# A change to a kernel

A Trainium2 kernel in Tile. Each change is traced through the code before it is run; then its result is given, and at the end why.

## The inputs

From the reference program:

~~~python
D_MODEL = 1024
BATCH = 1
SEQ = 256
DEPTH = 1
CHUNK = 64
PLE_DIM = 256
EPS = 1e-6
D_SGU = 1024
SGU_BLOCK = 128
SGU_HEADS = 8
SGU_HEAD_DIM = D_SGU // SGU_HEADS
D_CONV = 1024
CONV_WIDTH = 31
D_POOL = 1024
POOL_WINDOWS = (2, 4, 8, 16)
POOL_GROUPS = len(POOL_WINDOWS)
POOL_GROUP_DIM = D_POOL // POOL_GROUPS
N_BRANCH = 3
D_IN = 2 * D_SGU + 2 * D_CONV + D_POOL + N_BRANCH * D_MODEL
SPLITS = (2 * D_SGU, 2 * D_SGU + 2 * D_CONV, 2 * D_SGU + 2 * D_CONV + D_POOL)
D_FF = -(-8 * D_MODEL // (3 * 256)) * 256
DEPTH_2 = 2
N_MIXERS = 2
N_RET_LAYERS = (DEPTH_2 + 1) // 2
N_MLA_LAYERS = DEPTH_2 // 2
DN_ALPHA = (2.0 * DEPTH_2) ** 0.25
DN_BETA = (8.0 * DEPTH_2) ** -0.25
LN_EPS = 1e-5
ROPE_BASE = 10000.0
RET_HEADS = 4
RET_DK = D_MODEL // RET_HEADS
RET_DV = 2 * RET_DK
RET_HK = RET_HEADS * RET_DK
RET_HV = RET_HEADS * RET_DV
RET_IN = 2 * RET_HK + 2 * RET_HV
RET_CHUNK = 128
MLA_HEADS = 8
MLA_NOPE = 128
MLA_ROPE = 64
MLA_VDIM = 128
MLA_Q_RANK = 384
def setup_inputs(seed=0):
    out = dict(first_inputs(seed))
    for name, value in second_inputs(seed + 1).items():
        if name != "x":
            out[name + "_2"] = value
    return out
def setup_inputs(seed=0):
    import zlib
    import numpy as np
    out = dict(_drawn_inputs(seed))
    spreads = {}
    factors = {'g_sgu_v': 3.093,
     'b_sgu_v': 7.964,
     'b_dw': 3.241,
     'b_conv_ln': 7.104,
     'ret_gn_g_2': 8.0,
     'ret_gn_b_2': 8.0,
     'mla_q_norm_2': 8.0,
     'mla_kv_norm_2': 8.0,
     'peer_u_2': 2.939}
    for name, (base, spread) in spreads.items():
        noise = np.random.default_rng([zlib.crc32(name.encode()), seed]).standard_normal(out[name].shape)
        drawn = base * np.exp(spread * noise) if base else spread * noise
        out[name] = __import__('jax').numpy.asarray(drawn.astype(out[name].dtype))
    for name, factor in factors.items():
        out[name] = (out[name] * factor).astype(out[name].dtype)
    return out
~~~

## The kernel

This version passes the check below. Parts that the changes do not touch are left out, as marked.

~~~python
import math
from contextlib import ExitStack
import numpy as np
import concourse.bass as bass
import concourse.tile as tile
from concourse import mybir
from concourse._compat import with_exitstack
F32 = mybir.dt.float32
F32R = mybir.dt.float32r
F16 = mybir.dt.float16
I32 = mybir.dt.int32
U32 = mybir.dt.uint32
# ... lines 13 to 15 left out
P = 128
T = 256
D = 1024
KD = D // P
# ... lines 20 to 31 left out
    ("p_q0", 16, 1024), ("p_u0", 128, 1024), ("p_v0", 128, 1024),
    ("m_in", 8, 704), ("m_uqr", 3, 512), ("m_uqn", 3, 1024), ("m_kn", 2, 1024),
    ("m_v", 2, 1024), ("m_o", 8, 1024),
    ("p_q1", 16, 1024), ("p_u1", 128, 1024), ("p_v1", 128, 1024),
]
VECS = [
    ("g_mix_pre", 8), ("w_dw", 8 * CONV_W), ("b_dw", 8), ("g_conv", 8), ("b_conv", 8),
    ("s_pool", 8), ("g_ffn_pre", 8), ("gn_g", 16), ("gn_b", 16), ("q_norm", 3), ("kv_norm", 2),
    ("lm_g0", 8), ("lm_b0", 8), ("lf_g0", 8), ("lf_b0", 8), ("lm_g1", 8), ("lm_b1", 8),
    ("lgd", 8), ("g_mix_post", 8), ("g_ffn_post", 8), ("g_sv", 8), ("b_sv", 8),
]
VOFF = {}
_o = 0
for _n, _c in VECS:
    VOFF[_n] = _o
    _o += _c
NVEC = _o
CSTS = [("ident", 128), ("ones", 128), ("alphai", 128), ("invf", 1),
        ("invf64", 32)]
COFF = {}
_o = 0
for _n, _c in CSTS:
    COFF[_n] = _o
    _o += _c
NCST = _o
TWO_PI = 2.0 * math.pi
C1 = float(np.float32(6.28125))
C2 = float(np.float32(0.0019350051879882812))
C3 = float(np.float32(TWO_PI - C1 - C2))
MAGIC = float(1.5 * 2.0 ** 23)
F4 = {("w_gate", i) for i in range(1, 22, 2)}
AHEAD = 2
BUD = {"w_conv": 1.25, "w_pin": 1.5, "w_u": 1.5, "w_v": 1.5, "w_gate": 2.4, "w_sgo": 0.9, "w_pgr": 0.0, "w_po": 0.9}
RAW = 4
MB = (0.6, 3.0)
F3 = 2
LK = 1
WRM = 24
WR0 = 17
HS = {"p_q0": 3, "p_q1": 3}
HA = (5,)
RSCH = ((1, 0, (0, 1, 2)), (2, 4, (4, 5, 6)), (3, 8, (8, 9, 10)))
SK = 6
GH = 1
@with_exitstack
def fused_kernel(ctx: ExitStack, tc: tile.TileContext, a: dict, out: bass.AP):
    nc = tc.nc
    ctx.enter_context(tc.manual_schedule())
    const = ctx.enter_context(tc.tile_pool(name="const", bufs=1))
    keep = ctx.enter_context(tc.tile_pool(name="keep", bufs=1))
    wst = ctx.enter_context(tc.tile_pool(name="wst", bufs=1))
    sm = ctx.enter_context(tc.tile_pool(name="sm", bufs=2))
    dram = ctx.enter_context(tc.tile_pool(name="dram", bufs=2, space=bass.MemoryType.DRAM))
    ps_big = ctx.enter_context(tc.tile_pool(name="ps_big", bufs=1, space=bass.MemoryType.PSUM))
    ps_mm = ctx.enter_context(tc.tile_pool(name="ps_mm", bufs=2, space=bass.MemoryType.PSUM))
    ps_ax = ctx.enter_context(tc.tile_pool(name="ps_ax", bufs=2, space=bass.MemoryType.PSUM))
    cst = const.tile([P, NCST], F32, name="cst")
    vec = const.tile([P, NVEC], F32, name="vec")
# ... lines 90 to 96 stand in the diff
    def C(name, n=None):
        o = COFF[name]
        return cst[:, o:o + (n or dict(CSTS)[name])]
    def V(name, k):
        o = VOFF[name] + k
        return vec[:, o:o + 1]
    ident = C("ident")
    ones = C("ones")
    units = [(n, i, c) for n, cnt, c in PLAN for i in range(cnt)]
    raws, his, splits = {}, {}, {}
    st = {"dma": 0, "hi": 0, "split": 0, "use": 0, "credit": 0.0}
    bg = []
    def issue_dma(limit):
        while st["dma"] < min(limit, len(units)):
            j = st["dma"]
            n, i, c = units[j]
            r = wst.tile([P, 1024], F32, tag="raw", name=f"raw{j}", bufs=RAW)
            nc.sync.dma_start(out=r[:, :c], in_=a[n][i])
            raws[j] = r
            st["dma"] += 1
    def issue_hi(limit):
        while st["hi"] < min(limit, len(units)):
            j = st["hi"]
            issue_dma(j + 1)
            n, i, c = units[j]
            if (n, i) not in F4:
                hi = wst.tile([P, 1024], F32R, tag="whi", name=f"whi{j}", bufs=AHEAD + 1)
                nc.scalar.activation(out=hi[:, :c], in_=raws[j][:, :c], func=AF.Copy)
                his[j] = hi
            st["hi"] += 1
    def issue_split(limit):
        while st["split"] < min(limit, len(units)):
            j = st["split"]
            issue_hi(j + 1)
            n, i, c = units[j]
            r = raws.pop(j)
            if (n, i) in F4:
                splits[j] = (r,)
            else:
                hi = his.pop(j)
                lo = wst.tile([P, 1024], F32R, tag="wlo", name=f"wlo{j}", bufs=AHEAD + 1)
                nc.vector.tensor_tensor(out=lo[:, :c], in0=r[:, :c], in1=hi[:, :c].bitcast(F32), op=ALU.subtract)
                splits[j] = (hi, lo)
            st["split"] += 1
            issue_dma(j + 1 + RAW)
    def pump(budget):
        if not bg:
            return
        st["credit"] = min(st["credit"] + budget, 2.0)
        i = 0
        while st["credit"] > 0 and i < len(bg):
            try:
                c = next(bg[i])
            except StopIteration:
                bg.pop(i)
                continue
            if c is None:
                i += 1
            else:
                st["credit"] -= c
    def drain_bg(*gens):
        gens = list(gens or bg)
        while gens:
            for g in list(gens):
                try:
                    next(g)
                except StopIteration:
                    gens.remove(g)
                    if g in bg:
# ... lines 166 to 181 left out
    def mm3(ps, w, x, start, stop):
        nc.tensor.matmul(ps, w[0], x[0], start=start, stop=False, skip_group_check=True)
        nc.tensor.matmul(ps, w[0], x[1], start=False, stop=False, skip_group_check=True)
        nc.tensor.matmul(ps, w[1], x[0], start=False, stop=stop, skip_group_check=True)
    def steps(stages, n):
        for t in range(n + len(stages) - 1):
            for i, f in enumerate(stages):
                if 0 <= t - i < n:
                    f(t - i)
            yield
    def lin_fm(name, xhl, nk, nf, evac, k0=0, budget=0.0, head=0, produce=None, post=None, i0=0, f_base=0, x32=None):
        def x_of(k):
            return xhl[:, 0, k0 + k, :], xhl[:, 1, k0 + k, :]
        if head:
            ws = [take(name, i0 + i) for i in range(head)]
            pss = [bank(i)[:, :T] for i in range(head)]
            stages = produce if isinstance(produce, list) else [produce] if produce else []
            pipe = steps(stages, nk)
            for _ in range(len(stages) + 1 if stages else 0):
                next(pipe)
            for k in range(nk):
                next(pipe, None)
                s = slice(k * P, (k + 1) * P)
                for i in range(head):
                    if len(ws[i]) == 1:
                        nc.tensor.matmul(pss[i], ws[i][0][:, s], x32[:, k0 + k, :], start=(k == 0), stop=(k == nk - 1), skip_group_check=True)
                    else:
                        mm3(pss[i], (ws[i][0][:, s], ws[i][1][:, s]), x_of(k), k == 0, k == nk - 1)
                if post:
                    post(k)
                if k == HS.get(name, nk - 1):
                    run_ahead(1)
            if post:
                post(None)
        w = None
        for f in range(head, nf):
            ps = ps_mm.tile([P, 512], F32, tag="mm", name="lps")
            for k in range(nk):
                t = f * nk + k
                if t % 8 == 0:
                    w = weight(name, i0 + t // 8, budget)
                s = slice((t % 8) * P, (t % 8 + 1) * P)
                if len(w) == 1:
                    nc.tensor.matmul(ps[:, :T], w[0][:, s], x32[:, k0 + k, :], start=(k == 0), stop=(k == nk - 1), skip_group_check=True)
                else:
                    mm3(ps[:, :T], (w[0][:, s], w[1][:, s]), x_of(k), k == 0, k == nk - 1)
                if t % 8 == 7:
                    issue_hi(st["use"] + 1 + AHEAD)
            if head and f == head:
                if post:
                    post(-1)
                for i in range(head):
                    evac(f_base + i, pss[i])
            evac(f_base + f, ps[:, :T])
    def tm_half(w, ps, o, xh, xl, ncol, first, last):
        n = min(512, ncol - o)
        nc.tensor.matmul(ps[:, :n], xh, w[0][:, o:o + n], start=first, stop=False, skip_group_check=True)
        nc.tensor.matmul(ps[:, :n], xh, w[1][:, o:o + n], start=False, stop=False, skip_group_check=True)
# ... lines 240 to 247 stand in the diff
        for k in range(nk):
            w = take(name, i0 + k) if k < lead else weight(name, i0 + k, budget)
            if each:
                each(k)
            if mid and k == nk - 2:
                mid(psb)
            if after and k == nk - 1:
                table_ready()
            for b in range(2):
                xs = x_of(k, b)
                for h, ps in enumerate(psb[b]):
                    tm_half(w, ps, 512 * h, *xs, ncol, k == 0, k == nk - 1)
        if after:
            after(psb)
        if warm:
            keep_warm(warm)
        return psb
    def of_fm(xhl, k0=0):
        return lambda k, b: (xhl[:, 0, k0 + k, b * P:(b + 1) * P], xhl[:, 1, k0 + k, b * P:(b + 1) * P])
    def split_to(hi, lo, y):
        nc.scalar.activation(out=hi, in_=y, func=AF.Copy)
        nc.vector.tensor_tensor(out=lo, in0=y, in1=hi.bitcast(F32), op=ALU.subtract)
    def small(tag, n, dt=F32):
        return sm.tile([P, 8], dt, tag=tag, name=tag)[:, :n]
    def rstd_of(x, n):
        y, t = small("ry", n), small("rt", n)
        nc.vector.tensor_scalar(out=y.bitcast(I32), in0=x.bitcast(I32), scalar1=-0.5, scalar2=0x5F3759DF, op0=ALU.mult, op1=ALU.add)
        for _ in range(3):
            nc.vector.scalar_tensor_tensor(out=t, in0=y, scalar=-0.5, in1=y, op0=ALU.mult, op1=ALU.mult)
            nc.vector.tensor_tensor(out=t, in0=t, in1=x, op=ALU.mult)
            nc.vector.scalar_tensor_tensor(out=y, in0=t, scalar=1.5, in1=y, op0=ALU.add, op1=ALU.mult)
        return y
    nc.vector.memset(eps_t[:, 0:1], EPS1)
    nc.vector.memset(eps_t[:, 1:2], EPS2)
    def table_ready(func=AF.Sqrt):
        nc.scalar.activation(out=small("rt", 1), in_=eps_t[:, 0:1], func=func)
    def rstd_root(v, scale, eps, ahead=False):
        s, x = small("nm", 2), small("rx", 2)
        i = 0 if eps == EPS1 else 1
        nc.scalar.activation(out=s, in_=v, func=AF.Sqrt, scale=scale, bias=eps_t[:, i:i + 1])
        nc.vector.tensor_scalar(out=x, in0=v, scalar1=scale, scalar2=eps, op0=ALU.mult, op1=ALU.add)
        if ahead and GH:
            issue_hi(st["use"] + 3)
        return recip_root(s, x, 2)
    def recip_root(s, x, n):
        y, t = small("ry", n), small("rt", n)
        nc.vector.reciprocal(out=y, in_=s)
        nc.vector.scalar_tensor_tensor(out=t, in0=y, scalar=-0.5, in1=y, op0=ALU.mult, op1=ALU.mult)
        nc.vector.tensor_tensor(out=t, in0=t, in1=x, op=ALU.mult)
        nc.vector.scalar_tensor_tensor(out=y, in0=t, scalar=1.5, in1=y, op0=ALU.add, op1=ALU.mult)
        return y
    def ln_coeffs(rows, eps, root=False, ahead=False):
        return coeffs_of(ln_stats(rows), eps, root, ahead)
    def ln_stats(rows):
        bs = sm.tile([P, 2, 2, 6], F32, tag="bs", name="bs")
        mv = sm.tile([P, 2, 2], F32, tag="mv", name="mv")
        for b in range(2):
            for i, c in enumerate(rows[b]):
                nc.vector.bn_stats(out=bs[:, b, i, :], in_=c)
        for b in range(2):
            nc.vector.bn_aggr(out=mv[:, b, :], in_=bs[:, b, :len(rows[b]), :])
        return mv
    def coeffs_of(mv, eps, root=False, ahead=False):
        x, nm = small("rx", 2), small("nm", 2)
        if root:
            r = rstd_root(mv[:, :, 1], 1.0, eps, ahead)
        else:
            nc.vector.tensor_scalar(out=x, in0=mv[:, :, 1], scalar1=eps, scalar2=None, op0=ALU.add)
            r = rstd_of(x, 2)
        nc.vector.scalar_tensor_tensor(out=nm, in0=mv[:, :, 0], scalar=-1.0, in1=r, op0=ALU.mult, op1=ALU.mult)
        return r, nm
    def rms_coeff(rows, n, eps, junk):
        ss, x = sm.tile([P, 2, 2], F32, tag="ss", name="ss"), small("rx2", 2)
        for b in range(2):
            for i, c in enumerate(rows[b]):
                nc.scalar.activation(out=junk[:, :c.shape[-1]], in_=c, func=AF.Square, accum_out=ss[:, i, b:b + 1])
        if len(rows[0]) == 2:
            nc.vector.tensor_tensor(out=x, in0=ss[:, 0, :], in1=ss[:, 1, :], op=ALU.add)
        else:
            x = ss[:, 0, :]
        return rstd_root(x, 1.0 / n, eps, ahead=True)
    def transposes(src, k, ps):
        for b in range(2):
            nc.tensor.transpose(ps[:, b * P:(b + 1) * P], src[:, b, k * P:(k + 1) * P], ident)
    def ax():
        return ps_ax.tile([P, 512], F32, tag="ax", name="ax")
    def diags(r, pool):
        dgs = []
        for b in range(2):
            dg = pool.tile([P, P], F32, tag="dg", name="dg", bufs=2)
            nc.vector.tensor_scalar(out=dg, in0=ident, scalar1=r[:, b:b + 1], scalar2=None, op0=ALU.mult)
            dgs.append(dg)
        return dgs
    def spread(dgs, dst):
        ps = ax()
        for b in range(2):
            nc.tensor.matmul(ps[:, b * P:(b + 1) * P], ones, dgs[b], start=True, stop=True, skip_group_check=True)
        nc.vector.tensor_copy(out=dst, in_=ps[:, :T])
    def add_alpha_h(psb, h):
        for k in range(KD):
            for b in range(2):
# ... lines 349 to 355 stand in the diff
        return d
    class LnTail:
        def __init__(self, y, g, b_, h, hl):
            self.y, self.g, self.b_, self.h, self.hl = y, g, b_, h, hl
        def after(self, psb):
            r, nm = ln_coeffs(psb, EPS2, root=True, ahead=True)
            for h in range(2):
                s_ = slice(512 * h, 512 * h + 512)
                nc.vector.tensor_scalar(out=self.y[:, 1, s_], in0=psb[1][h], scalar1=r[:, 1:2], scalar2=nm[:, 1:2], op0=ALU.mult, op1=ALU.add)
                nc.scalar.activation(out=self.y[:, 0, s_], in_=psb[0][h], func=AF.Identity, scale=r[:, 0:1], bias=nm[:, 0:1])
        def rows(self, k):
            ps = ax()
            transposes(self.y, k, ps)
            nc.scalar.activation(out=self.h[:, k, :], in_=ps[:, :T], func=AF.Identity, scale=V(self.g, k), bias=V(self.b_, k))
        def split(self, k):
            if k in HA:
                nc.scalar.activation(out=self.hl[:, 0, k, :], in_=self.h[:, k, :], func=AF.Copy)
            else:
                nc.vector.tensor_copy(out=self.hl[:, 0, k, :], in_=self.h[:, k, :])
            nc.vector.tensor_tensor(out=self.hl[:, 1, k, :], in0=self.h[:, k, :], in1=self.hl[:, 0, k, :].bitcast(F32), op=ALU.subtract)
    def sincos(ang, sn, cs, pool, n, c1=0.9, c2=1.2):
        k = pool.tile([P, n], F32, tag="sck", name="sck")
        nc.vector.tensor_scalar(out=k, in0=ang, scalar1=1.0 / TWO_PI, scalar2=None, op0=ALU.mult)
        nc.vector.tensor_scalar(out=k, in0=k, scalar1=MAGIC, scalar2=None, op0=ALU.add)
        nc.vector.tensor_scalar(out=k, in0=k, scalar1=-MAGIC, scalar2=None, op0=ALU.add)
        yield c1
        for c in (C1, C2, C3):
            nc.vector.scalar_tensor_tensor(out=ang, in0=k, scalar=-c, in1=ang, op0=ALU.mult, op1=ALU.add)
        yield c2
        nc.vector.tensor_scalar(out=ang, in0=ang, scalar1=float(np.float32(3.1415925)), scalar2=float(np.float32(-3.1415925)), op0=ALU.min, op1=ALU.max)
        yield None
        nc.scalar.activation(out=k, in_=ang, func=AF.Abs)
        nc.scalar.activation(out=sn, in_=ang, func=AF.Sin)
        yield None
        nc.vector.tensor_scalar(out=k, in0=k, scalar1=-1.0, scalar2=math.pi / 2, op0=ALU.mult, op1=ALU.add)
        yield None
        nc.scalar.activation(out=cs, in_=k, func=AF.Sin)
        yield None
    TB = ExitStack()
    tb = TB.enter_context(tc.tile_pool(name="tb", bufs=1))
    sn = tb.tile([P, T], F32, name="sn")
    cs = tb.tile([P, T], F32, name="cs")
    B1 = ExitStack()
    b1 = B1.enter_context(tc.tile_pool(name="b1", bufs=1))
    xT = b1.tile([P, KD, T], F32, tag="xT", name="xT")
    bA = b1.tile([P, T], F32, tag="bA", name="bA")
    MX = ExitStack()
    mx = MX.enter_context(tc.tile_pool(name="mx", bufs=1))
    gates = mx.tile([P, 24, T], F32, tag="gates", name="gates")
    SG = ExitStack()
    for i in range(4):
        nc.sync.dma_start(out=xT[:, 2 * i:2 * i + 2, :], in_=a["xT"][:, 2 * i:2 * i + 2, :])
    nc.sync.dma_start(out=cst, in_=a["cst"])
    issue_dma(1)
    nc.sync.dma_start(out=vec, in_=a["vec"])
    issue_dma(RAW)
    nc.sync.dma_start(out=io, in_=a["io"])
# ... lines 413 to 416 left out
    def sq_mm(sq, k, ssp):
        for b in range(2):
            nc.tensor.matmul(ssp[:, b:b + 1], sq[:, b * P:(b + 1) * P], ones[:, 0:1], start=(k == 0 and b == 0), stop=(k == KD - 1),
                             skip_group_check=True)
# ... lines 421 to 433 left out
    for k in range(2):
        for b in range(2):
            nc.tensor.matmul(ssp[:, b:b + 1], gates[:, k, b * P:(b + 1) * P], ones[:, 0:1], start=(k == 0 and b == 0), stop=(k == 1),
                             skip_group_check=True)
# ... lines 438 to 441 left out
    hl = new_hl()
    hn32 = mx.tile([P, KD, T], F32, tag="hn32", name="hn32")
    def pr_x(k):
        nc.vector.scalar_tensor_tensor(out=hn32[:, k, :], in0=xT[:, k, :], scalar=V("g_mix_pre", k), in1=bA, op0=ALU.mult, op1=ALU.mult)
        nc.scalar.activation(out=hl[:, 0, k, :], in_=hn32[:, k, :], func=AF.Copy)
    def pr_x2(k):
        nc.vector.tensor_tensor(out=hl[:, 1, k, :], in0=hn32[:, k, :], in1=hl[:, 0, k, :].bitcast(F32), op=ALU.subtract)
# ... lines 449 to 452 left out
    held = {}
# ... lines 454 to 505 left out
    lin_fm("w_conv", hl, KD, 16, ev_conv, head=2, produce=[pr_x, pr_x2], budget=BUD["w_conv"], x32=hn32)
# ... lines 507 to 516 left out
    psb = lin_tm("w_pin", of_fm(hl), KD, budget=BUD["w_pin"])
    for b in range(2):
        for o in (0, 512):
            nc.scalar.activation(out=pin[:, b, o:o + 512], in_=psb[b][o // 512], func=AF.Copy)
    u = mx.tile([P, KD, T], F32, tag="u", name="u")
    def ev_u(f, ps):
        nc.scalar.activation(out=u[:, f, :], in_=ps, func=AF.Gelu_apprx_tanh)
    lin_fm("w_u", hl, KD, 8, ev_u, budget=BUD["w_u"])
    psb = lin_tm("w_v", of_fm(hl), KD, budget=BUD["w_v"])
    v = mx.tile([P, 2, 1024], F32, tag="v", name="v")
    for b in range(2):
        for o in (0, 512):
            nc.scalar.activation(out=v[:, b, o:o + 512], in_=psb[b][o // 512], func=AF.Gelu_apprx_tanh)
    hl2 = mx.tile([P, 2, KD, T], F32R, tag="hl2", name="hl2")
    def sgu():
        yield None
        for o in range(0, 8, 4):
            ps = bank(o // 4)
            nc.tensor.matmul(ps, ones, wsT[:, o:o + 4, :].rearrange("p h i -> p (h i)"), start=True, stop=True)
            yield None
            for h in range(o, o + 4):
                nc.vector.scalar_tensor_tensor(out=bsr[:, h, :], in0=ps[:, (h - o) * P:(h - o + 1) * P], scalar=V("b_sv", h), in1=bsr[:, h, :],
                                               op0=ALU.mult, op1=ALU.add)
            yield 1.1
        r, nm = ln_coeffs([[v[:, b, 0:512], v[:, b, 512:1024]] for b in range(2)], EPS1)
        yield 2.4
        yield 2.2
        yield None
        for b in range(2):
            nc.scalar.activation(out=v[:, b, :], in_=v[:, b, :], func=AF.Identity, scale=r[:, b:b + 1], bias=nm[:, b:b + 1])
            yield None
        for h in range(8):
            ps = bank(2 + h % 2)
            for b in range(2):
                nc.tensor.matmul(ps[:, b * P:(b + 1) * P], v[:, b, h * P:(h + 1) * P], wsT[:, h, :], start=True, stop=True, skip_group_check=True)
            yield None
            t = tmp(mx, "sgt")
            nc.vector.scalar_tensor_tensor(out=t.rearrange("p (b i) -> p b i", b=2), in0=ps[:, :T].rearrange("p (b i) -> p b i", b=2),
                                           scalar=V("g_sv", h), in1=bsr[:, h:h + 1, :].to_broadcast([P, 2, P]), op0=ALU.mult, op1=ALU.add)
            nc.vector.tensor_tensor(out=t, in0=t, in1=u[:, h, :], op=ALU.mult)
            split_to(hl2[:, 0, h, :], hl2[:, 1, h, :], t)
            yield 1.1
    g_sgu = sgu()
    bg.insert(0, g_sgu)
    def ev_gate(f, ps):
        nc.scalar.activation(out=gates[:, f, :], in_=ps, func=AF.Sigmoid)
    lin_fm("w_gate", hl, KD, 24, ev_gate, budget=BUD["w_gate"], x32=hn32)
    drain_bg(g_sgu)
    def mk_branch(gi, first, last=None):
        def ev(f, ps):
            if first and f == 0:
                held["m"] = mx.tile([P, KD, T], F32, tag="v", name="merged")
            merged = held["m"]
            if first:
                nc.vector.tensor_tensor(out=merged[:, f, :], in0=ps, in1=gates[:, gi * 8 + f, :], op=ALU.mult)
                return
            t = tmp(mx, "brt")
            nc.vector.tensor_tensor(out=t, in0=ps, in1=gates[:, gi * 8 + f, :], op=ALU.mult)
            nc.vector.tensor_tensor(out=merged[:, f, :], in0=merged[:, f, :], in1=t, op=ALU.add)
            if last is not None and f > 0:
                late(f - 1)
# ... lines 578 to 584 stand in the diff
        p2 = ax()
        s_ = slice(f * P, (f + 1) * P)
        nc.tensor.matmul(p2[:, 0:T], pin[:, 0, s_], band[:, f // 2, 0:T], start=True, stop=False, skip_group_check=True)
        nc.tensor.matmul(p2[:, P:T], pin[:, 1, s_], band[:, f // 2, T:T + P], start=False, stop=True, skip_group_check=True)
        nc.scalar.activation(out=hl3[:, 0, f, :], in_=p2[:, :T], func=AF.Copy)
        nc.vector.tensor_tensor(out=hl3[:, 1, f, :], in0=p2[:, :T], in1=hl3[:, 0, f, :].bitcast(F32), op=ALU.subtract)
    lin_fm("w_sgo", hl2, KD, 8, ev_sgo, budget=BUD["w_sgo"])
    hl4 = mx.tile([P, 2, KD, T], F32R, tag="hl2", name="hl4")
    def ev_pgr(c, ps):
        nc.scalar.activation(out=hl4[:, 0, c, :], in_=ps, func=AF.Copy, scale=V("s_pool", c))
        nc.vector.scalar_tensor_tensor(out=hl4[:, 1, c, :], in0=ps, scalar=V("s_pool", c), in1=hl4[:, 0, c, :].bitcast(F32),
                                       op0=ALU.mult, op1=ALU.subtract)
    for gi in range(4):
        for f in range(2):
            c = 2 * gi + f
            gp = bank(c % 4)[:, :T]
            for k in range(2):
                t = gi * 4 + f * 2 + k
                if t % 8 == 0:
                    w = weight("w_pgr", t // 8, BUD["w_pgr"])
                s = slice((t % 8) * P, (t % 8 + 1) * P)
                mm3(gp, (w[0][:, s], w[1][:, s]), (hl3[:, 0, 2 * gi + k, :], hl3[:, 1, 2 * gi + k, :]), k == 0, k == 1)
            ev_pgr(c, gp)
    SG.close()
# ... lines 609 to 615 stand in the diff
        transposes(acct[:, c // 4], c % 4, ps)
        t = cvt[c] = hn32[:, c, :]
        nc.scalar.activation(out=t, in_=ps[:, :T], func=AF.Silu, scale=V("g_conv", c), bias=V("b_conv", c))
    def pr_conv2(c):
        split_to(hl3[:, 0, c, :], hl3[:, 1, c, :], cvt.pop(c))
    hl5 = mx.tile([P, 2, KD, T], F32R, tag="hl2", name="hl5")
    lin_fm("w_co", hl3, KD, 8, mk_branch(1, False, last=hl5), head=2, produce=[pr_conv1, pr_conv2])
    late(KD - 1)
    class RmsTail:
        def __init__(self, y, junk, g, h_in, h_out):
            self.y, self.junk, self.g, self.h_in, self.h_out = y, junk, g, h_in, h_out
        def after(self, psb):
            r = rms_coeff(psb, D, EPS1, self.junk)
            for h in range(2):
                s_ = slice(512 * h, 512 * h + 512)
                nc.vector.tensor_scalar(out=self.y[:, 1, s_], in0=psb[1][h], scalar1=r[:, 1:2], scalar2=None, op0=ALU.mult)
                nc.scalar.activation(out=self.y[:, 0, s_], in_=psb[0][h], func=AF.Copy, scale=r[:, 0:1])
        def residual(self, k):
            ps = ax()
            transposes(self.y, k, ps)
            nc.vector.scalar_tensor_tensor(out=self.h_out[:, k, :], in0=ps[:, :T], scalar=V(self.g, k), in1=self.h_in[:, k, :],
                                           op0=ALU.mult, op1=ALU.add)
    h1 = b1.tile([P, KD, T], F32, tag="h1", name="h1")
    y1 = mx.tile([P, 2, 1024], F32, tag="u", name="y1")
    junk = mx.tile([P, 512], F32, tag="cin", name="junk")
    rt1 = RmsTail(y1, junk, "g_mix_post", xT, h1)
    lin_tm("w_out", of_fm(hl5), KD, after=rt1.after, warm=WRM)
    hl = new_hl()
    sqs = {}
    sqp = {}
    def pr_ffn(k):
        nc.scalar.activation(out=hl[:, 0, k, :], in_=h1[:, k, :], func=AF.Copy, scale=V("g_ffn_pre", k))
        nc.vector.scalar_tensor_tensor(out=hl[:, 1, k, :], in0=h1[:, k, :], scalar=V("g_ffn_pre", k), in1=hl[:, 0, k, :].bitcast(F32),
                                       op0=ALU.mult, op1=ALU.subtract)
        sqs[k] = sq_sum(h1[:, k, :], b1)
    FF = ExitStack()
    def post_ffn(k):
        if k is None:
            sq_mm(sqs.pop(KD - 1), KD - 1, sqp["ps"])
            sqp["dg"] = diags(rms_of(sqp["ps"], D, EPS1, root=True), b1)
            table_ready(AF.Silu)
            return
        if k < 0:
            spread(sqp["dg"], bA)
            return
        if k == 0:
            sqp["ps"] = bank(2)
        else:
            sq_mm(sqs.pop(k - 1), k - 1, sqp["ps"])
    ff_box = {}
    def ev_ff(f, ps):
        if "p" not in ff_box:
            MX.close()
            ff_box["p"] = FF.enter_context(tc.tile_pool(name="ff", bufs=1))
            ff_box["fhl"] = ff_box["p"].tile([P, 2, NFF, T], F32R, name="fhl")
        ff, fhl = ff_box["p"], ff_box["fhl"]
        j = f // 2
# ... lines 673 to 687 left out
    lin_fm("w_fi", hl, KD, 2 * NFF, ev_ff, head=2, produce=[rt1.residual, pr_ffn], post=post_ffn)
# ... lines 689 to 742 left out
    pps = [p_.tile([P, 512], F32, tag=t, name="pps") for p_, t in ((ps_ax, "ax"), (ps_mm, "mm")) for _ in range(2)]
# ... lines 744 to 763 left out
    hl = new_hl()
    def ev_pleg(f, ps):
# ... lines 766 to 769 left out
        if f > 0:
            split_to(hl[:, 0, f - 1, :], hl[:, 1, f - 1, :], h3[:, f - 1, :])
    lin_fm("w_pleg", hlp, KD, 8, ev_pleg, head=2, produce=[rt2.residual, pr_h2])
    split_to(hl[:, 0, KD - 1, :], hl[:, 1, KD - 1, :], h3[:, KD - 1, :])
# ... lines 774 to 797 left out
    lin_fm("r_qk", hl, KD, 16, ev_qk, head=2)
# ... lines 799 to 836 left out
    for hf in range(2):
        psb = lin_tm("r_v", of_fm(hl), KD, i0=8 * hf, each=rv_each if hf else None)
# ... lines 839 to 845 left out
        if hf == 0:
            for hd in range(4):
                ps = ax()
                for mb in range(2):
                    for k in range(2):
                        nc.tensor.matmul(ps[:, mb * T:(mb + 1) * T], kr[:, 2 * hd + k, mb * P:(mb + 1) * P], qr[:, 2 * hd + k, :],
                                         start=(k == 0), stop=(k == 1), skip_group_check=True)
# ... lines 853 to 855 left out
        for hd, y0, at in RSCH:
# ... lines 857 to 859 left out
        for hd, y0, at in RSCH:
            if f in at:
                ret_n(hd, at.index(f))
    lin_fm("r_g", hl, KD, 16, ev_g)
# ... lines 864 to 866 left out
    hl = new_hl()
    lt = LnTail(yl, "lm_g0", "lm_b0", hm, hl)
    lin_tm("r_o", of_fm(yhl), 16, mid=lambda psb: add_alpha_h(psb, hre), after=lt.after, warm=WRM)
    NCAND = 80
    NEG = -3.0e38
    def peer(layer, hl, lt, hm, scope, after_of, mid_of=None, beside_v=()):
# ... lines 873 to 877 left out
        def open_x():
# ... lines 879 to 881 left out
            PE = ExitStack()
            pb = PE.enter_context(tc.tile_pool(name=f"pb{layer}", bufs=1))
            box["PE"] = PE
            X = box["X"] = pb.tile([P, P, T], F32, name="X")
            box["pp"] = PE.enter_context(tc.tile_pool(name=f"pp{layer}", bufs=1))
# ... lines 887 to 898 left out
            for nm_, sh, dt in (("tv0", [16, 16], F32), ("tv1", [16, 16], F32), ("ti0", [16, 16], U32), ("ti1", [16, 16], U32),
                                ("cv", [8, NCAND], F32), ("gt", [16, 16], F32), ("sm", [16, 1], F32)):
                box[nm_] = scratch(sh, dt)
        def ev_q(f, ps):
            if f == 0:
                open_x()
                bg.append(topk())
            pp = box["pp"]
            q = pp.tile([P, T], F32, tag=("o1", "ohh", "ohl")[f % 3], name="q", bufs=2)
            nc.scalar.activation(out=q, in_=ps, func=AF.Copy)
            box[("q", f)] = q
            if f >= 4:
                score(f - 4)
            if f == 8:
                table_ready(AF.Gelu)
            if f == 15:
                score(12)
        def score(f):
            q = box.pop(("q", f))
            p2 = ax()
            for b in range(2):
                nc.tensor.matmul(p2[:, b * P:(b + 1) * P], q[:, b * P:(b + 1) * P], box["keys"][:, f, :], start=True, stop=True, skip_group_check=True)
            nc.scalar.activation(out=box["sc"][:, :, f, :], in_=p2[:, :T].rearrange("p (b k) -> p b k", b=2), func=AF.Copy)
            done["s"] = f + 1
        def topk():
            pp, sc, cv = box["pp"], box["sc"], box["cv"]
            i1h, i2h, gh, gl = (pp.tile([P, T, 2], F16, name=n) for n in ("i1h", "i2h", "gh", "gl"))
            box.update(i1h=i1h, i2h=i2h, gh=gh, gl=gl)
            def twice(x):
                return x.unsqueeze(2).to_broadcast([P, x.shape[-1], 2])
            for g in range(16):
                while done["s"] <= g:
                    yield None
                tvs = [box[f"tv{b}"][:, g, :] for b in range(2)]
                tis = [box[f"ti{b}"][:, g, :] for b in range(2)]
                ss_ = [sc[:, b, g, :] for b in range(2)]
                for b in range(2):
                    nc.vector.max(out=tvs[b][:, 0:8], in_=ss_[b])
                yield 0.4
                for b in range(2):
                    nc.vector.max_index(out=tis[b][:, 0:8], in_max=tvs[b][:, 0:8], in_values=ss_[b])
                yield 0.4
                for b in range(2):
                    nc.vector.match_replace(out=ss_[b], in_to_replace=tvs[b][:, 0:8], in_values=ss_[b], imm_value=NEG)
                yield 0.4
                for b in range(2):
                    nc.vector.max(out=tvs[b][:, 8:16], in_=ss_[b])
                yield 0.4
                for b in range(2):
                    nc.vector.max_index(out=tis[b][:, 8:16], in_max=tvs[b][:, 8:16], in_values=ss_[b])
                yield 0.4
            big = [sc.rearrange("p b g k -> p (b g k)")[:, 1024 * i:1024 * (i + 1)].bitcast(F16).rearrange("p (h r k) -> p h r k", h=8, r=16) for i in range(4)]
            B16 = [P, 8, 16, 16]
            for b in range(2):
                tv, ti = box[f"tv{b}"], box[f"ti{b}"]
                tvv = tv.rearrange("p (h c) k -> p h c k", c=2)
                tiv = ti.rearrange("p (h c) k -> p h c k", c=2)
                nc.vector.tensor_tensor(out=cv[:, :, 0:16], in0=tvv[:, :, 0, 0:1].to_broadcast([P, 8, 16]), in1=tvv[:, :, 1, :], op=ALU.add)
                nc.vector.tensor_tensor(out=cv[:, :, 16:72].rearrange("p h (r k) -> p h r k", r=7), in0=tvv[:, :, 0, 1:8].unsqueeze(3).to_broadcast([P, 8, 7, 8]),
                                        in1=tvv[:, :, 1:2, 0:8].to_broadcast([P, 8, 7, 8]), op=ALU.add)
                nc.vector.tensor_tensor(out=cv[:, :, 72:80], in0=tvv[:, :, 0, 8:16], in1=tvv[:, :, 1, 0:1].to_broadcast([P, 8, 8]), op=ALU.add)
                yield 1.1
# ... lines 961 to 967 stand in the diff
                    for hd, cw in hds:
                        nc.vector.max_index(out=tp[:, hd, 0:8], in_max=ts[:, hd, 0:8], in_values=cv[:, hd, :])
                    for hd, cw in hds:
                        nc.vector.match_replace(out=cw, in_to_replace=ts[:, hd, 0:8], in_values=cv[:, hd, :], imm_value=NEG)
                    if h0 in (0, 4):
                        c = h0 // 4
                        nc.scalar.activation(out=big[2 * c], in_=tiv[:, :, c, :].unsqueeze(3).to_broadcast(B16), func=AF.Copy)
                    yield 0.9
                    for hd, cw in hds:
                        nc.vector.max(out=ts[:, hd, 8:16], in_=cw)
                    for hd, cw in hds:
                        nc.vector.max_index(out=tp[:, hd, 8:16], in_max=ts[:, hd, 8:16], in_values=cw)
                    yield 0.6
                nc.vector.tensor_tensor(out=box["gt"][:, 8 * b:8 * b + 8, :], in0=ts, in1=ts[:, :, 0:1].to_broadcast([P, 8, 16]), op=ALU.subtract)
                row, col = (pp.tile([P, 8, 16], I32, tag=t, name=t) for t in ("row", "col"))
                r1, r2, m, e = (pp.tile([P, 8, 16], F16, tag=t, name=t) for t in ("r1", "r2", "rm", "re"))
                nc.vector.tensor_scalar(out=row, in0=tp.bitcast(I32), scalar1=3, scalar2=None, op0=ALU.logical_shift_right)
                nc.vector.tensor_scalar(out=col, in0=tp.bitcast(I32), scalar1=7, scalar2=None, op0=ALU.bitwise_and)
                nc.vector.tensor_scalar(out=r1, in0=row, scalar1=-1.0, scalar2=0.0, op0=ALU.add, op1=ALU.max)
                nc.vector.tensor_scalar(out=e, in0=row, scalar1=1.0, scalar2=8.0, op0=ALU.is_equal, op1=ALU.mult)
                yield 0.8
                nc.vector.tensor_scalar(out=m, in0=row, scalar1=9.0, scalar2=None, op0=ALU.is_equal)
                nc.vector.tensor_copy(out=r2, in_=col)
                nc.vector.tensor_tensor(out=m, in0=m, in1=r2, op=ALU.mult)
                nc.vector.tensor_tensor(out=r2, in0=r2, in1=e, op=ALU.add)
                nc.vector.tensor_tensor(out=r1, in0=r1, in1=m, op=ALU.add)
                nc.vector.tensor_tensor(out=r2, in0=r2, in1=m, op=ALU.subtract)
                yield 0.8
                ei = [pp.tile([P, 8, 16], F32, tag=t, name=n) for t, n in (("row", "ei1"), ("col", "ei2"))]
                ios = iota16.unsqueeze(1).to_broadcast(B16)
                rb = [r.unsqueeze(2).to_broadcast(B16) for r in (r1, r2)]
                for c in range(2):
                    nc.vector.tensor_tensor(out=big[2 * c + 1], in0=rb[c], in1=ios, op=ALU.is_equal)
                    yield 1.1
                for c in range(2):
                    nc.vector.tensor_tensor(out=big[2 * c + 1], in0=big[2 * c + 1], in1=big[2 * c], op=ALU.mult)
                    yield 1.1
                for n in (8, 4, 2, 1):
                    for c in range(2):
                        x = big[2 * c + 1]
                        dst = x[:, :, 0:n, :] if n > 1 else ei[c].unsqueeze(2)
                        nc.vector.tensor_tensor(out=dst, in0=x[:, :, 0:n, :], in1=x[:, :, n:2 * n, :], op=ALU.add)
                    yield 0.15 + 0.13 * n
                ps = ax()
                for i, x in enumerate(ei):
                    nc.tensor.transpose(ps[:, i * P:(i + 1) * P], x.rearrange("p h k -> p (h k)"), ident)
                yield 0.3
                yield None
                bs = slice(b * P, (b + 1) * P)
                for i, dst in enumerate((i1h, i2h)):
                    nc.scalar.activation(out=dst[:, bs, :], in_=twice(ps[:, i * P:(i + 1) * P]), func=AF.Copy)
            gt, sm = box["gt"], box["sm"]
            nc.scalar.activation(out=gt, in_=gt, func=AF.Exp)
            yield None
            yield None
            nc.vector.tensor_reduce(out=sm, in_=gt, axis=AX.X, op=ALU.add)
            nc.vector.reciprocal(out=sm, in_=sm)
            nc.vector.tensor_scalar(out=sm, in0=sm, scalar1=4096.0, scalar2=None, op0=ALU.mult)
# ... lines 1026 to 1036 left out
        lin_fm(f"p_q{layer}", hl, KD, 16, ev_q, head=2, produce=[lt.rows, lt.split], budget=1.2)
        X, pp = box["X"], box["pp"]
# ... lines 1039 to 1042 left out
        def g_onehot():
            n = gst["oh"]
            o1, oh_, ol = (pp.tile([P, 4, P], F16, tag=t, name=t, bufs=2) for t in ("o1", "ohh", "ohl"))
            o2 = pp.tile([P, 4, P], F16, tag="o2", name="o2", bufs=1)
# ... lines 1047 to 1059 left out
        def g_mm():
# ... lines 1061 to 1063 left out
            for j in range(4):
                s = slice(j * P, (j + 1) * P)
                nc.tensor.matmul(ps[:, s], oh_[:, j, :], o1[:, j, :], start=True, stop=False, skip_group_check=True)
                nc.tensor.matmul(ps[:, s], ol[:, j, :], o1[:, j, :], start=False, stop=True, skip_group_check=True)
# ... lines 1068 to 1081 left out
        def finish(e, more, beside=None):
# ... lines 1083 to 1087 left out
            if td > 0:
                gl_ = pp.tile([P, T], F32, tag="gel", name="gel", bufs=2)
# ... lines 1090 to 1099 left out
        for e in range(P):
            w = take(f"p_u{layer}", e)
            ps = bank(e % 4) if e < P - 4 else ps_mm.tile([P, 512], F32, tag="mm", name="ups")
            for k in range(KD):
                s = slice(k * P, (k + 1) * P)
                mm3(ps[:, :T], (w[0][:, s], w[1][:, s]), (hl[:, 0, k, :], hl[:, 1, k, :]), k == 0, k == KD - 1)
# ... lines 1106 to 1133 left out
        h_ = keep.tile([P, KD, T], F32, tag="hl", name="hre")
        nc.gpsimd.dma_start(out=h_, in_=box["hsp"])
        cs_ = {}
        def prep(e):
            if e >= P or e in cs_:
                return
            ch = pp.tile([P, T], F32R, tag="o1", name="ch", bufs=2)
            cl = pp.tile([P, T], F32R, tag="ohh", name="cl", bufs=2)
# ... lines 1142 to 1159 left out
    def after0(X):
# ... lines 1161 to 1165 left out
        hl2_box["hl"], hl2_box["hm"] = hl_, hm_
        return hl2_box["lt"].after
    sc2 = keep.tile([P, 2, 2, 1, 32], F32, name="sc2")
    sn2, cs2 = sc2[:, 0], sc2[:, 1]
    def angles():
        nc.gpsimd.dma_start(out=posc, in_=a["posc"])
        posf = eps_t[:, 2:4]
        ang = keep.tile([P, 64], F32, name="angm")
        for _ in range(16):
# ... lines 1175 to 1179 left out
        yield from sincos(ang, sn2.rearrange("p b o f -> p (b o f)"), cs2.rearrange("p b o f -> p (b o f)"), keep, 64, 2.5, 2.5)
    PE0, X = peer(0, hl, lt, hm, [RT, TB], after0, beside_v=[angles()])
    lt, hl, hm = hl2_box["lt"], hl2_box["hl"], hl2_box["hm"]
    pipe = steps([lt.rows, lt.split], KD)
    def x_of_m(k, b):
        if b == 0:
            for _ in range(1 if k else 4):
                next(pipe, None)
        return of_fm(hl)(k, b)
# ... lines 1189 to 1203 left out
        ps = ax()
# ... lines 1205 to 1254 left out
        ps = ax()
# ... lines 1256 to 1278 left out
    def att_scores(hd):
        pr = ml.tile([P, 2, T], F32, tag="pr", name="pr", bufs=2)
        rs = slice(64 * (hd % 2), 64 * (hd % 2) + 64)
        ps = ps_mm.tile([P, 512], F32, tag="mm", name="aps")
        for b in range(2):
            o = ps[:, b * T:(b + 1) * T]
            qs = slice(b * P, (b + 1) * P)
            nc.tensor.matmul(o, qnT[:, hd, qs], knT[:, hd, :], start=True, stop=False, skip_group_check=True)
            nc.tensor.matmul(o, qrT[rs, hd // 2, qs], krT[rs, :], start=False, stop=True, skip_group_check=True)
# ... lines 1288 to 1300 left out
        ps = ax()
# ... lines 1302 to 1308 left out
        ps = ax()
# ... lines 1310 to 1333 left out
    hl = new_hl()
    lt = LnTail(yl, "lm_g1", "lm_b1", hm, hl)
# ... lines 1336 to 1354 left out
    PE1, X = peer(1, hl, lt, hm, [ML], after1, mid1)
# ... lines 1356 to 1362 left out
def _constants():
# ... lines 1364 to 1366 left out
    c["ones"] = np.ones((P, P), f)
# ... lines 1368 to 1379 left out
    return {"cst": np.concatenate([c[n_] for n_, _ in CSTS], axis=1).astype(f), "band": c["band"],
            "rfb": np.concatenate([c["rf"], c["rb"]], axis=1)}
def _layout(i):
# ... lines 1383 to 1443 left out
    a["vec"] = np.concatenate([v[n] for n, _ in VECS], axis=1)
# ... lines 1445 to 1462 left out
~~~

## The check

Each version is built for the chip and then run in the instruction-level simulator with its race detector on. The run must end, and the outputs must be finite and agree with the reference within bounds. A version can fail by a data race, a semaphore race, a deadlock, NaN or inf, wrong values, a read of memory that it has not written, or a refusal by the build. The simulator fills memory that was never written with NaN and refuses most reads of bytes that still belong to an earlier tile. Tile gives a tile its slot at its first write; tiles of one tag take their slots in the order in which the code first writes them, while other ready work may be reordered; a deadlock over slots is found when the kernel is built.

## Change 1, to the kernel above

~~~diff
--- before.py
+++ after.py
@@ -90,7 +90,7 @@
     io = const.tile([P, 384], F16, name="io")
     iota = io[:, 0:P]
     iota16 = io[:, P:384].rearrange("p (r k) -> p r k", r=16)
-    idle = const.tile([P, 384], F16, name="idle")
+    idle = const.tile([P, 128], F16, name="idle")
     nc.vector.memset(idle, 1.0)
     eps_t = const.tile([P, 4], F32, name="eps_t")
     posc = const.tile([P, 2], I32, name="posc")
@@ -240,8 +240,8 @@
         nc.tensor.matmul(ps[:, :n], xl, w[0][:, o:o + n], start=False, stop=last, skip_group_check=True)
     def keep_warm(n):
         ps = ax()
-        for _ in range(n):
-            nc.tensor.matmul(ps[:, 0:384], idle[:, 0:P], idle, start=True, stop=True, skip_group_check=True)
+        for _ in range(3 * n):
+            nc.tensor.matmul(ps[:, 0:P], idle, idle, start=True, stop=True, skip_group_check=True)
     def lin_tm(name, x_of, nk, ncol=1024, i0=0, budget=0.0, mid=None, after=None, psb=None, each=None, lead=0, warm=0):
         if psb is None:
             psb = [[bank(0), bank(1)], [bank(2), bank(3)]]
@@ -349,7 +349,11 @@
                 nc.tensor.matmul(psb[b][k // 4][:, (k % 4) * P:(k % 4 + 1) * P], h[:, k, b * P:(b + 1) * P], C("alphai"),
                                  start=False, stop=False, skip_group_check=True)
     def new_hl():
-        return keep.tile([P, 2, KD, T], F32R, tag="hl", name="hl")
+        return hl_tile("hl")
+    HLK, HLS = T + 16, KD * (T + 16) + 8
+    def hl_tile(name):
+        t = keep.tile([P, 2 * HLS], F32R, tag="hl", name=name).rearrange("p (a x) -> p a x", a=2)
+        return t[:, :, 0:KD * HLK].rearrange("p a (k t) -> p a k t", k=KD)[:, :, :, 0:T]
     def spill(h):
         d = dram.tile([P, KD, T], F32, tag="hsp", name="hsp")
         nc.gpsimd.dma_start(out=d, in_=h)
@@ -578,7 +582,7 @@
         return ev
     def late(f):
         split_to(hl5[:, 0, f, :], hl5[:, 1, f, :], held["m"][:, f, :])
-    hl3 = keep.tile([P, 2, KD, T], F32R, tag="hl", name="hl3")
+    hl3 = hl_tile("hl3")
     br_s = mk_branch(0, True)
     def ev_sgo(f, ps):
         br_s(f, ps)
@@ -609,7 +613,7 @@
     table_ready()
     lin_fm("w_po", hl4, KD, 8, mk_branch(2, False), budget=BUD["w_po"])
     drain_bg()
-    hl3 = keep.tile([P, 2, KD, T], F32R, tag="hl", name="hl3b")
+    hl3 = hl_tile("hl3b")
     cvt = {}
     def pr_conv1(c):
         ps = ax()
@@ -961,7 +965,7 @@
                 ts = pp.tile([P, 8, 16], F32, tag="ts", name="ts")
                 tp = pp.tile([P, 8, 16], U32, tag="tp", name="tp")
                 for h0 in range(0, 8, 2):
-                    cws = [pp.tile([P, NCAND], F32, tag="cw", name="cw", bufs=2) for _ in range(2)]
+                    cws = [pp.tile([P, NCAND], F32, tag="cw", name="cw", bufs=1) for _ in range(2)]
                     hds = list(zip((h0, h0 + 1), cws))
                     for hd, cw in hds:
                         nc.vector.max(out=ts[:, hd, 0:8], in_=cv[:, hd, :])
~~~

### Trace

1. The hunks in order.
 - `idle` shrinks from `[P, 384]` to `[P, 128]` F16 in `const`, 512 bytes less per partition.
 - `keep_warm` issues `3 * n` matmuls of 128 columns instead of `n` of 384, into an `ax` PSUM tile.
 - `new_hl` calls a new `hl_tile`: flat `[P, 2 * HLS]` F32R in `keep`, tag `hl`, returned as a padded 4-D view.
 - `hl3` and the second `hl3` (tile name `hl3b`) use `hl_tile`.
 - In `topk`, tag `cw` goes from `bufs=2` to `bufs=1`.

2. `idle`. `nc.vector.memset(idle, 1.0)` covers all 128 columns. The printed reader is `keep_warm`, which now uses `idle` as both operands, [128,128] by [128,128]. Could another line read columns 128 to 383? None printed does; the left-out lines are not guessed at. The stationary operand is 128 columns, as before.

3. `keep_warm`. `ps = ax()` is a `[P, 512]` F32 tile, one 2 KiB bank. With `WRM = 24` the loop makes 72 matmuls, each `start=True, stop=True`, into `ps[:, 0:P]`. The Trainium skill's PSUM page says a first matmul clears the bits of its bank and quadrants and overwrites, so nothing accumulates between trips. Could the clear strike an open group? The bank belongs to this `ax` tile alone, and the accumulators in `psb` are other banks. All 72 writes come from one engine and one row tile, in order. Nothing reads the tile, so its values are immaterial. This closes.

4. Arithmetic of `hl_tile`. `HLK = 256 + 16 = 272`; `HLS = 8 * 272 + 8 = 2184`; the flat tile has 4368 elements, 17472 bytes, against the former 2 * 8 * 256 * 4 = 16384. `rearrange("p (a x) -> p a x", a=2)` gives [P, 2, 2184]. `0:KD * HLK` keeps 2176, which splits into 8 by 272, and `0:T` keeps 256. The result is [P, 2, 8, 256], the old shape. Element (a, k, t) lies at 2184a + 272k + t. First: 0. Middle (0, 4, 0): 1088. Last (1, 7, 255): 2184 + 1904 + 255 = 4343, inside 4368.

5. Do any uses of this view break? `xhl[:, 0, k0 + k, :]` gives 256 contiguous elements; `of_fm` takes 128 of them; `split_to` and `pr_x` write 256. Each offset is a whole number of 4-byte words, so alignment holds. The partition remains dim 0 with one row per step, and no later dim steps across partitions. A whole-view use would still have three free dims, and none appears on the printed lines.

6. Is a pad word ever read? The pads are columns 256 to 271 of each k and the 8 words ending each half. `split`, `pr_ffn`, `pr_conv2` and `ev_pgr` index `k` or `c` and take `:`, which stops at `T`. Pads stay unread. For `hl3`, `ev_sgo`'s companion code writes `hl3[:, 0, f, :]` and `hl3[:, 1, f, :]` before `w_pgr` reads them, and for the second `hl3`, `pr_conv2` writes before `w_co` reads. The slot order under `hl` is unaltered; `hre`, `[P, KD, T]`, is smaller than the slot and shares it as before.

7. Names. `HLK, HLS` and `hl_tile` are bound in `fused_kernel` before the first call, `hl = new_hl()`; `new_hl` only looks `hl_tile` up when called. The `(a x)` letters clash with nothing, since they are inside the pattern string.

8. Space. `hl` adds 1088 bytes; `idle` returns 512, and one `cw` slot of 80 * 4 = 320 bytes is returned only within `pp`. Net growth is 576 bytes outside `peer` and 256 within. The total cannot be formed because many pool lines are left out. A refusal remains possible but unproven.

9. `cw`. The line is `cws = [pp.tile(..., tag="cw", name="cw", bufs=1) for _ in range(2)]`, giving two tiles, cw0 and cw1, with one slot. `tile()` itself takes no slot; the first write does. First trip, `h0 = 0`: `max` for heads 0 and 1 writes `ts`; `max_index` writes `tp`; neither touches `cw`. Then the loop `nc.vector.match_replace(out=cw, ...)` writes cw0 for head 0, which takes the slot, and next writes cw1 for head 1.

10. What frees the slot for cw1? A tile's release depends on all its accessors. Those of cw0 are the `match_replace`, then, after `yield 0.9`, `nc.vector.max(out=ts[:, hd, 8:16], in_=cw)` and `nc.vector.max_index(..., in_values=cw)` for head 0. Both are traced after cw1's `match_replace`, on the same VectorE queue.

11. Could those two readers run ahead of cw1's write? By data alone they need only cw0 and `ts[:, 0, 8:16]`, so a free scheduler could try it. But the kernel enters `tc.manual_schedule()` at its head, whose evident meaning is that the written order is the issue order. On VectorE, cw1's `match_replace` therefore stands before cw0's `max`. The Trainium skill's PSUM page calls VectorE's queue strict FIFO. The write waits for a release which needs instructions queued behind it.

12. Does the generator form help? `yield 0.9` returns to `pump`, which at most lets foreground instructions come between the two halves; cw0's readers still come only when the generator resumes, after both writes. The middle trip `h0 = 4` and last `h0 = 6` have the same shape. With `bufs=2` each trip's pair had its own two slots, and the next trip waited only on readers written earlier.

13. Ranking. The `hl` view, its pads and the warm-up matmuls close. Space cannot be decided, with a small net growth. The single `cw` slot with two live tiles gives a wait cycle on VectorE in the first `topk` pass when code order is kept, found when the kernel is built. The remaining doubt is whether readers may be moved ahead. The forecast is a deadlock over the `cw` slot.

Verdict before the run: it deadlocks (chance of passing: 13 in 100).

### Result

The version deadlocked.

~~~text
DeadlockException: Deadlock detected!
Tile hre_14777 (needed by I-14778, InstDMACopy from kernel.py::1139) is waiting for a slot of tag 'hl' of pool 'keep' (bufs=1); all of that tag's slots are held by hl_7809.
Tile cw_9514 (needed by I-9520, InstMatchReplace from kernel.py::975) is waiting for a slot of tag 'cw' (without tag= or offset=, a tile's tag is its name) of pool 'pp0' (bufs=1); all of that tag's slots are held by cw_9513.
Tile raw274_9526 (needed by I-9527, InstDMACopy from kernel.py::114) is waiting for a slot of tag 'raw' of pool 'wst' (bufs=4); all of that tag's slots are held by raw270_9366, raw271_9404, raw272_9444, raw273_9483.
If the tiles on a line above must be live at the same time, raise bufs= for their tag or give some of them another tag.
  line 1463, in kernel: with _tile.TileContext(nc) as tc:
~~~

## Trying a fix

Steps 9 to 11 found this fault: cw_9514, wanted by the InstMatchReplace I-9520, is the second tile of the pair, and cw_9513 holds the one slot of tag 'cw' in pool 'pp0'. The 'hl' and 'raw' lines are likely waits behind it. The pair needs two slots again.

~~~diff
--- before.py
+++ after.py
@@ -966,5 +966,5 @@
                 tp = pp.tile([P, 8, 16], U32, tag="tp", name="tp")
                 for h0 in range(0, 8, 2):
-                    cws = [pp.tile([P, NCAND], F32, tag="cw", name="cw", bufs=1) for _ in range(2)]
+                    cws = [pp.tile([P, NCAND], F32, tag="cw", name="cw", bufs=2) for _ in range(2)]
                     hds = list(zip((h0, h0 + 1), cws))
                     for hd, cw in hds:
~~~

With two slots both match_replace writes proceed, and the next pair waits only on readers written earlier, as in the passing kernel. The padded 'hl' view and the 128-column warm-up stay. The risk is space: 'hl' adds 1088 bytes per partition, 'idle' returns 512, and the second cw slot takes back 320, so the net growth is 576 bytes inside peer too. Left-out pools may be tight there, since X alone takes 128 KiB. Chance of passing: 77 in 100.

The patched version was refused by the build.

~~~text
ValueError: Not enough space for pool "pp0" with 16.625 kb per partition, max_allocated=0 in MemoryType.SB. There was 16.40625 kb per partition left
  Pool allocated at kernel.py:890
  line 1464, in kernel: fused_kernel(tc, aps, o)
~~~

### A second try, on top of the first

The first deadlock's cause stands; the run does not contradict it. The patch fell short, because it bought the second slot with space the change had spent. The refusal says 'pp0' wants 16.625 kb and 16.40625 kb are left: 224 bytes too few. The padded 'hl' adds 1088 bytes, 'idle' returns 512, so 576 more are taken outside 'pp0'; the second cw slot is 80 * 4 = 320 bytes. Without it 'pp0' wants 16.3125 kb, which fits, and the first run did reach the scheduling that ends the TileContext. So one slot must serve the pair. Each head's match_replace has to be followed by its own max and max_index before the next head's tile is written. Shrinking the pad would also find space, but it would undo part of the change.

~~~diff
--- before.py
+++ after.py
@@ -966,19 +966,17 @@
                 tp = pp.tile([P, 8, 16], U32, tag="tp", name="tp")
                 for h0 in range(0, 8, 2):
-                    cws = [pp.tile([P, NCAND], F32, tag="cw", name="cw", bufs=2) for _ in range(2)]
-                    hds = list(zip((h0, h0 + 1), cws))
-                    for hd, cw in hds:
+                    hds = (h0, h0 + 1)
+                    for hd in hds:
                         nc.vector.max(out=ts[:, hd, 0:8], in_=cv[:, hd, :])
-                    for hd, cw in hds:
+                    for hd in hds:
                         nc.vector.max_index(out=tp[:, hd, 0:8], in_max=ts[:, hd, 0:8], in_values=cv[:, hd, :])
-                    for hd, cw in hds:
-                        nc.vector.match_replace(out=cw, in_to_replace=ts[:, hd, 0:8], in_values=cv[:, hd, :], imm_value=NEG)
                     if h0 in (0, 4):
                         c = h0 // 4
                         nc.scalar.activation(out=big[2 * c], in_=tiv[:, :, c, :].unsqueeze(3).to_broadcast(B16), func=AF.Copy)
                     yield 0.9
-                    for hd, cw in hds:
+                    for hd in hds:
+                        cw = pp.tile([P, NCAND], F32, tag="cw", name="cw", bufs=1)
+                        nc.vector.match_replace(out=cw, in_to_replace=ts[:, hd, 0:8], in_values=cv[:, hd, :], imm_value=NEG)
                         nc.vector.max(out=ts[:, hd, 8:16], in_=cw)
-                    for hd, cw in hds:
                         nc.vector.max_index(out=tp[:, hd, 8:16], in_max=ts[:, hd, 8:16], in_values=cw)
                     yield 0.6
~~~

Each cw tile is now written and read out before the next is written, so one slot suffices in written order. The values are unchanged: cv is next rewritten only after all four trips. 'pp0' wants 16.3125 kb of 16.40625, and the first run's pool sizes, the same as here, were not refused. The remaining risk is a second slot wait behind the first, such as 'hl' or 'raw', or a fault seen only when the kernel runs. Chance of passing: 90 in 100.

The patched version passed the check.

The run confirms that one `cw` slot serves both heads once each tile is read out before the next is written; this was not run on a chip. The patch cures the fault and keeps every hunk of the change. It gives up the pairing of the two heads for `match_replace` and for the `max` and `max_index` that read `cw`, and it moves `match_replace` behind `yield 0.9`; the first `max` and `max_index` stay paired. The first try's "The pair needs two slots again" is false, and so is "must" in the second's "one slot must serve the pair": a smaller pad would also free space.

## Why change 1 failed

Tile gives a slot at a tile's first write and frees it after the last of the tile's accessors. Under `tc.manual_schedule()` the written order stands on an engine, and every writer and reader of `cw` is on VectorE, so with one slot every reader of a `cw` tile has to be written before the next one's first write. Before the change, `bufs=2` protected the pair.

The first try's run showed a second limit: a pool has to fit in the space left when it is allocated. The kernel before the change had 352 bytes to spare there, less than the 576 by which `hl` and `idle` grew the rest; the change as made fitted only through the 320 bytes it took from `cw`.

On a chip. The build stops while the instructions are being ordered, so no program exists and nothing reaches a chip.

The trace in hindsight. Steps 9 to 12 decided it, and they hold: two tiles, one slot, and readers written after the second write. One slip, which decides nothing, is in step 6: it lists `ev_pgr` among the users of the padded view, but that function writes `hl4`, a tile of tag `hl2` that the change does not pad. Step 11 rested on a guess, the "evident meaning" of `tc.manual_schedule()`; the result fits it. The doubt of step 13, whether the readers may be moved ahead, is settled: they were not. Step 8's space doubt is settled too: the patched version keeps the padded `hl`, the smaller `idle` and one `cw` slot, and it fits, while with a second `cw` slot the build refused it.

To carry over. When a tag's `bufs` is lowered in a kernel under `tc.manual_schedule()`, count in code order how many tiles of that tag are live at once, each from its first write to its last access. If they are more than the slots, and the accesses that would free a slot stand behind the waiting write on its engine or depend on it, the build deadlocks. Before raising `bufs` again, check that the space is still free; if it is not, free space elsewhere, or move readers ahead of later first writes until no more tiles are live than there are slots.
